# Forward pass of a hybrid attention and FFN model on 256 tokens

A Trainium2 kernel in Tile, and a series of changes to it. Each change is traced through the code, then its result is given.

The kernel runs 256 tokens of width 1024 as two 128-row halves through FFN, convolution, differential-attention and mixed attention/recurrence blocks. `Stream` loads weight chunks by DMA into three `raw` buffers and splits each piece of up to 1024 columns into a float32r high part on ScalarE and a remainder on VectorE, held in ten `hl` slots for each part. The weight matmuls use three products of high and low parts. Matmul results go to PSUM tags `mm`, `tr` and `acc`, which together fill the eight banks. `Tail` closes each block's output sums for token half 0 and then half 1, while `Bound` applies the residual, the norm and the transposes for the next block. Tile derives every semaphore and slot wait, and `ordered()` ties each compute engine's instructions inside its blocks to the order of the code.

## The inputs

The reference program's inputs, by name, type and shape:

~~~text
x: float32 [1, 256, 1024]
g_norm: float32 [2, 6, 1024]
w_ffn_gate: float32 [2, 2, 1024, 2816]
w_ffn_up: float32 [2, 2, 1024, 2816]
w_ffn_down: float32 [2, 2, 2816, 1024]
w_conv_in: float32 [1, 1024, 3072]
w_conv: float32 [1, 3, 1024]
w_conv_out: float32 [1, 1024, 1024]
g_kv: float32 [1024]
w_kv: float32 [1024, 2048]
w_q: float32 [1, 1024, 1024]
lambda_q1: float32 [1, 64]
lambda_k1: float32 [1, 64]
lambda_q2: float32 [1, 64]
lambda_k2: float32 [1, 64]
g_subln: float32 [1, 128]
w_o: float32 [1, 1024, 1024]
positions_2: int32 [1, 256]
norm1_g_2: float32 [1, 1024]
w_in_2: float32 [1, 1024, 5400]
lb_param_2: float32 [2, 512]
hgrn_norm_g_2: float32 [1, 128]
cmp_pe_k_2: float32 [1, 32, 64]
cmp_pe_v_2: float32 [1, 32, 64]
cmp_w1_k_2: float32 [1, 2048, 256]
cmp_w2_k_2: float32 [1, 256, 64]
cmp_w1_v_2: float32 [1, 2048, 256]
cmp_w2_v_2: float32 [1, 256, 64]
w_br_a_2: float32 [1, 512, 1024]
w_br_b_2: float32 [1, 512, 1024]
w_out_2: float32 [1, 1024, 1024]
norm2_g_2: float32 [1, 1024]
w_ff1_2: float32 [1, 1024, 4096]
w_ff2_2: float32 [1, 4096, 1024]
final_g_2: float32 [1024]
~~~

## The kernel

This version passes the check below. Parts that the changes do not touch are left out, as marked.

~~~python
import math
from contextlib import ExitStack, contextmanager
import numpy as np
import concourse.bass as bass
import concourse.tile as tile
from concourse import mybir
from concourse._compat import with_exitstack
F32 = mybir.dt.float32
F32R = mybir.dt.float32r
BF16 = mybir.dt.bfloat16
I32 = mybir.dt.int32
U8 = mybir.dt.uint8
AF = mybir.ActivationFunctionType
OP = mybir.AluOpType
AX = mybir.AxisListType
P = 128
T = 256
D = 1024
KD = D // P
FT = 22
FT2 = 32
LAG = 8
HB = 13
EPS = 1e-6
NEG = -1e30
LAMBDA_INIT = 0.8 - 0.6 * math.exp(-0.3)
MAGIC = 1.5 * 2.0 ** 23
PI_F = 3.1415925
GELU_C = math.sqrt(2.0 / math.pi)
C_ID, C_NEG, C_TRI, C_UP, C_IND, C_CADD, C_CBIN, C_FREQ, C_HH = 0, 128, 256, 384, 512, 514, 546, 578, 586
C_WC, C_SUB, C_NG, C_PE, C_W2K, C_W2V, C_LAM, C_N = 598, 622, 624, 752, 784, 1040, 1168, 1424
def _two_pi_parts():
    rest, parts = 2.0 * math.pi, []
    for _ in range(3):
        e = 2.0 ** (math.floor(math.log2(rest)) - 7)
        parts.append(math.floor(rest / e) * e)
        rest -= parts[-1]
    return parts + [rest]
TWO_PI_PARTS = _two_pi_parts()
def _consts():
# ... lines 41 to 55 left out
def _plan():
    chunks = []
    pos = {"w": 0, "kv": 0}
    def add(n, w=1024, src="w", side=False):
        for _ in range(n // 2):
            chunks.append((src, pos[src], w, side))
            pos[src] += 1
    def ffn(nf, per, nq=2):
        add(4 * nq, side=True)
        add(LAG * per - 4 * nq)
        for f in range(LAG, nf, 2):
            add(2 * per)
            add(2)
        add(LAG)
    ffn(FT, 2, 1)
    add(8, side=True)
    add(16)
    add(8)
# ... lines 74 to 91 left out
    def __init__(self, c, h, l):
        self.c, self.h, self.l = c, h, l
class Stream:
    RAW = 3
    SLOTS = 10
# ... lines 97 to 110 left out
    def load(self, fine=0):
        while self.loaded < (fine or self.n) and self.loaded < self.RAW + self.n_lo // 2:
            c = self.loaded
            src, i, w, _ = self.chunks[c]
            t = self.raw_pool.tile([P, 2, 1024], F32, name=f"raw{c}", tag="raw")
            ap = self.srcs[src][i]
            if fine:
                for k in range(2):
                    self.nc.sync.dma_start(t[:, k, :w], ap[:, k])
            else:
                self.nc.sync.dma_start(t[:, :, :w], ap)
            self.raw[c] = t
            self.loaded += 1
    def views(self, i, part):
        c, s = divmod(i, 2)
        _, _, w, side = self.chunks[c]
        r, d = self.raw[c], self.parts[i][part]
        if not side:
            return r[:, s, :w], d[:, :w]
        return (r[:, :, s * 512:s * 512 + 512].rearrange("p s (k c) -> p s k c", k=4),
                d.rearrange("p (k s c) -> p s k c", k=4, s=2))
    def hi(self):
        i = self.n_hi
        if i >= 2 * self.n or (i >= self.SLOTS and i - self.SLOTS not in self.free):
            return False
        self.load()
        if i // 2 not in self.raw:
            return False
        self.parts[i] = tuple(self.hl_pool.tile([P, 1024], F32R, name=f"{t}{i}", tag=t) for t in ("wh", "wl"))
        r, h = self.views(i, 0)
        self.nc.scalar.activation(h, r, AF.Copy)
        self.n_hi += 1
        return True
    def lo(self):
        i = self.n_lo
        if i >= self.n_hi:
            return False
        r, h = self.views(i, 0)
        _, l = self.views(i, 1)
        self.nc.vector.tensor_tensor(l, r, h.bitcast(F32), op=OP.subtract)
        self.n_lo += 1
        self.load()
        return True
    def pump(self, n=1):
        for _ in range(n):
            self.hi()
            self.lo()
    def take(self, n=1):
        out = []
        for c in range(self.taken, self.taken + n):
            while self.n_lo < 2 * c + 2:
                k = self.n_lo
                self.pump()
                assert self.n_lo > k, c
            (h0, l0), (h1, l1) = self.parts[2 * c], self.parts[2 * c + 1]
            out.append(Chunk(c, (h0, h1), (l0, l1)))
        self.taken += n
        return out
    def done(self, ch, s=None):
        for k in (0, 1) if s is None else (s,):
            self.free.add(2 * ch.c + k)
@with_exitstack
def tile_model(ctx: ExitStack, tc: tile.TileContext, w, wkv, x_in, gains, cst_in, pos_in, lbp, out):
    nc = tc.nc
    pool = ctx.enter_context(tc.tile_pool(name="sb", bufs=1))
    raw_pool = ctx.enter_context(tc.tile_pool(name="raw", bufs=Stream.RAW))
    hl_pool = ctx.enter_context(tc.tile_pool(name="hl", bufs=Stream.SLOTS))
    psum = ctx.enter_context(tc.tile_pool(name="ps", bufs=2, space=bass.MemoryType.PSUM))
    uid = [0]
    def sb(shape, tag, dt=F32, bufs=1):
        uid[0] += 1
        return pool.tile(shape, dt, name=f"{tag}_{uid[0]}", tag=tag, bufs=bufs)
    def ps(tag, n=512):
        uid[0] += 1
        return psum.tile([P, n], F32, name=f"{tag}_{uid[0]}", tag=tag)
    def bcast(src, off, n):
        return bass.AP(tensor=src.tensor, offset=src.offset + off, ap=[[0, P], [1, n]])
    st = Stream(nc, raw_pool, hl_pool, {"w": w, "kv": wkv})
    g0 = sb([1, D], "gain", bufs=2)
    nc.gpsimd.dma_start(g0, gains[0:1, :])
    x = sb([P, 2, D], "x")
    nc.sync.dma_start(x[:, 0], x_in[0:P, :])
    cst = sb([P, C_LAM], "cst")
    nc.scalar.dma_start(cst[:, :P], cst_in[:, :P])
    ident = cst[:, C_ID:C_ID + P]
    ones = sb([1, P], "ct")
    nc.vector.memset(ones, 1.0)
    half = sb([P, 8], "half")
    nc.vector.memset(half, -0.5)
    warm = sb([P, 1], "warm")
    nc.scalar.activation(warm, half[:, :1], AF.Silu)
    wc = cst[:, C_WC:C_WC + 24].rearrange("p (k j) -> p k j", j=3)
    def gain_load(i):
        g = sb([P, D], "gain", bufs=2)
        nc.sync.dma_start(g, bcast(gains, i * D, D))
        return g
    def rsqrt(ss, n, tag):
        k = ss.shape[-1]
        v = sb([P, k], tag + "v", bufs=2)
        r = sb([P, k], tag + "r", bufs=2)
        nc.vector.tensor_scalar(v, ss, 1.0 / n, EPS, op0=OP.mult, op1=OP.add)
        nc.gpsimd.tensor_tensor(r, v, half[:, :k], op=OP.pow)
        return r
    class Bound:
# ... lines 215 to 225 left out
        def pre(self, n):
            return self.g[1][:, n * 512:(n + 1) * 512]
        def prep(self):
            for i in range(2):
                self.prep1(i)
        def prep1(self, i):
            if self.ids[i] is not None and self.g[i] is None:
                self.g[i] = gain_load(self.ids[i])
        def square(self, src, n, key):
            if n == 0:
                self.ss[key] = sb([P, 2], "ss", bufs=2)
            junk = sb([P, 512], "junk", BF16)
            nc.scalar.activation(junk, src, AF.Square, accum_out=self.ss[key][:, n:n + 1])
# ... lines 239 to 261 left out
        def c2(self, tb):
            if self.ids[0] is None:
                return
            r = self.r[tb]
            for n in range(2):
                c = slice(n * 512, (n + 1) * 512)
                nc.vector.scalar_tensor_tensor(x[:, tb, c], self.t[tb][:, c], r, x[:, tb, c], op0=OP.mult, op1=OP.add)
                self.square(x[:, tb, c], n, tb)
# ... lines 270 to 277 left out
        def gain(self, tb, n):
            c = slice(n * 512, (n + 1) * 512)
            nc.vector.tensor_tensor(self.xn[tb][:, c], x[:, tb, c], self.pre(n), op=OP.mult)
        def scale(self, tb, n):
            c = slice(n * 512, (n + 1) * 512)
            nc.vector.tensor_scalar(self.xn[tb][:, c], self.xn[tb][:, c], self.r[tb], None, op0=OP.mult)
        def c3a(self, tb):
            self.xn[tb] = sb([P, D], "tmp", bufs=2)
            for n in range(2):
                self.gain(tb, n)
                if self.ids[0] is not None:
                    self.root(tb, n)
        def c3b(self, tb):
            self.scale(tb, 0)
            self.scale(tb, 1)
        def c3(self, tb):
            self.c3a(tb)
            self.c3b(tb)
        def fill(self, tb):
            if self.kind is None:
                return
            if tb == 0:
                self.xt = XT(self.kind)
            self.xt.fill(tb, self.xn[tb])
    class XT:
        def __init__(self, kind):
            if kind == "xt":
                self.h = sb([P, KD, T], "xth", F32R)
                self.l = sb([P, KD, T], "xtl", F32R)
                self.tiles = None
            else:
                self.tiles = [(htile(), htile()) for _ in range(KD // 2)]
        def H(self, k, tb=None):
            v = self.h[:, k] if self.tiles is None else self.tiles[k // 2][0][:, k % 2]
            return v if tb is None else v[:, tb * P:(tb + 1) * P]
        def L(self, k, tb=None):
            v = self.l[:, k] if self.tiles is None else self.tiles[k // 2][1][:, k % 2]
            return v if tb is None else v[:, tb * P:(tb + 1) * P]
        def fill(self, tb, xn):
            cs = slice(tb * P, (tb + 1) * P)
            for hf in range(2):
                pt = ps("tr")
                for j in range(4):
                    k = hf * 4 + j
                    nc.tensor.transpose(pt[:, j * P:(j + 1) * P], xn[:, k * P:(k + 1) * P], ident)
                if self.tiles is None:
                    ks = slice(hf * 4, hf * 4 + 4)
                    v = pt.rearrange("p (k t) -> p k t", k=4)
                    nc.scalar.activation(self.h[:, ks, cs], v, AF.Copy)
                    nc.vector.tensor_tensor(self.l[:, ks, cs], v, self.h[:, ks, cs].bitcast(F32), op=OP.subtract)
                else:
                    for j in range(2):
                        h, l = (t[:, :, cs] for t in self.tiles[hf * 2 + j])
                        v = pt[:, j * 2 * P:(j + 1) * 2 * P].rearrange("p (k t) -> p k t", k=2)
                        nc.scalar.activation(h, v, AF.Copy)
                        nc.vector.tensor_tensor(l, v, h.bitcast(F32), op=OP.subtract)
    def mm(o, a, b, start, stop):
        nc.tensor.matmul(o, lhsT=a, rhs=b, start=start, stop=stop)
    def ws_piece(o, ch, s, xt, ks=range(KD)):
        ks = list(ks)
        wh, wl = ch.h[s], ch.l[s]
        for i, k in enumerate(ks):
            c = slice(k * P, (k + 1) * P)
            mm(o, wh[:, c], xt.H(k), i == 0, False)
            mm(o, wh[:, c], xt.L(k), False, False)
            mm(o, wl[:, c], xt.H(k), False, i == len(ks) - 1)
    def xs_mm(o, ah, al, bh, bl, start, stop):
        mm(o, ah, bh, start, False)
        mm(o, al, bh, False, False)
        mm(o, ah, bl, False, stop)
    def row(acc, tb, n, h, ch, s, start, stop):
        t = slice(tb * P, (tb + 1) * P)
        c = slice(n * 512, (n + 1) * 512)
        xs_mm(acc(tb, n), h[0][:, t], h[1][:, t], ch.h[s][:, c], ch.l[s][:, c], start, stop)
    def new_acc():
        t = [ps("acc", D).rearrange("p (t c) -> p t c", t=2) for _ in range(2)]
        return lambda tb, n: t[n][:, tb]
    last = {}
    def split(dst, src):
        last["act"] = nc.scalar.activation(dst[:, 0], src, AF.Copy).ins
        last["dve"] = nc.vector.tensor_tensor(dst[:, 1], src, dst[:, 0].bitcast(F32), op=OP.subtract).ins
    class Order:
        def __init__(self):
            self.at = 0
            self.prev = {}
        def mark(self, keep):
            traced = nc.cur_bb.bb.instructions
            for i in traced[self.at:]:
                if i.engine not in (nc.tensor.engine, nc.scalar.engine, nc.vector.engine, nc.gpsimd.engine):
                    continue
                if keep and i.engine in self.prev:
                    tc.add_manual_dep(
# ... lines 370 to 376 left out
    def ordered():
        order.mark(False)
        yield
        order.mark(True)
    def later(f):
        with tc.issue_after(last["act"]), tc.issue_after(last["dve"]):
            f()
    def htile():
        return sb([P, 2, T], "h", F32R, bufs=HB)
    def stage_ab(bd, evac, nq=2):
        xt = bd.xt
        chunks = st.take(2 * nq)
        with ordered():
            for tb in range(2):
                for q in range(nq):
                    o = ps("mm")
                    for i in range(2):
                        ch = chunks[2 * q + i]
                        if tb == 0 and q == nq - 1 and i == 1:
                            bd.fill(1)
                            st.pump(2)
                        oo = o[:, i * 256:(i + 1) * 256]
# ... lines 399 to 418 left out
    def relu_tok(stg):
        def f(q, tb, o):
            h = sb([P, 4, P], "h", F32, bufs=HB)
            ev = sb([P, D], "ev", bufs=2)
            nc.scalar.activation(ev[:, :512], o, AF.Relu)
            nc.vector.scalar_tensor_tensor(h.rearrange("p f t -> p (f t)"), o, 0.0, ev[:, :512], op0=OP.max, op1=OP.mult)
            stg[q, tb] = h
        return f
    def copy_tok(stg):
        def f(q, tb, o):
            h = sb([P, 4, P], "h", F32, bufs=HB)
            nc.scalar.activation(h.rearrange("p f t -> p (f t)"), o, AF.Copy)
            stg[q, tb] = h
        return f
    def ab_T(stg, per_q, f0, n=2):
        o = ps("tr").rearrange("p (s t) -> p s t", s=2)
        for i in range(n):
            q, j = divmod(f0 + i, per_q)
            for tb in range(2):
                nc.tensor.transpose(o[:, i, tb * P:(tb + 1) * P], stg[q, tb][:, j], ident)
        return o
    def ffn_evac(o):
        ev = sb([P, 4, T], "ev", bufs=2)
        s, hf = ev[:, 0], ev[:, 1]
        nc.scalar.activation(s, o[:, 0], AF.Silu)
        nc.vector.tensor_tensor(hf, s, o[:, 1], op=OP.mult)
        h = htile()
        split(h, hf)
        return h[:, 0], h[:, 1]
    def relu_evac(o):
# ... lines 449 to 451 left out
        nc.scalar.activation(s, o, AF.Relu)
        nc.vector.scalar_tensor_tensor(hf, o, 0.0, s, op0=OP.max, op1=OP.mult)
        h = htile()
        split(h, hf)
        return h[:, 0], h[:, 1]
    class Tail:
        def __init__(self, hs, chunks, acc, first, bd):
            self.hs, self.chunks, self.acc, self.first, self.bd = hs, chunks, acc, first, bd
            self.n = len(hs)
        def row(self, tb, i):
            last = i == self.n - 1
            for n in range(2):
                row(self.acc, tb, n, self.hs[i], self.chunks[i // 2], i % 2, self.first and i == 0, last)
                if last:
                    self.bd.c1(tb, self.acc(tb, n), n)
            if tb:
                st.done(self.chunks[i // 2], i % 2)
        def lead(self):
            with ordered():
                for i in range(self.n - 1):
                    self.row(0, i)
                    st.pump()
        def close(self, at=None, ahead=0):
            bd, n = self.bd, self.n
            at = n - 1 if at is None else at
            with ordered():
                for i in range(at, n):
                    self.row(0, i)
                rows = list(range(ahead, n - 1))
                for i in rows[:2]:
                    self.row(1, i)
                st.hi()
                bd.c2(0)
                bd.c3a(0)
                st.hi()
                st.lo()
                bd.c3b(0)
                for i in rows[2:4]:
                    self.row(1, i)
                    st.hi()
                    st.lo()
                for i in rows[4:]:
                    self.row(1, i)
                    st.hi()
                st.lo()
                bd.fill(0)
                self.row(1, n - 1)
                st.hi()
                st.lo()
                bd.c2(1)
                bd.c3a(1)
                st.lo()
                bd.c3b(1)
                while st.lo():
                    pass
    def tail(hs, chunks, acc, first, bd):
        t = Tail(hs, chunks, acc, first, bd)
        t.lead()
        t.close()
    def ffn(bd, nf, per, out_bd, hooks, nq=2):
        stg = {}
        stage_ab(bd, (silu_tok if per == 2 else relu_tok)(stg), nq)
        xt = bd.xt
        evac = ffn_evac if per == 2 else relu_evac
        acc = new_acc()
        na = 4 * nq // per
        pq = 4 // per
        hs = [None] * nf
        late = list(range(0, na, 2))
        def ab_pair(f0):
            o = ab_T(stg, pq, f0)
            for i in range(2):
                h = htile()
                split(h, o[:, i])
                hs[f0 + i] = (h[:, 0], h[:, 1])
        pend = []
        for f in range(na, nf):
            with ordered():
                o = ps("mm").rearrange("p (s t) -> p s t", s=2)
                for g in range(per):
# ... lines 532 to 534 left out
                    ch, s = pend.pop(0)
                    ws_piece(o[:, g], ch, s, xt)
                    st.pump()
                    st.done(ch, s)
# ... lines 539 to 556 left out
        tail(hs[nf - LAG:], st.take(LAG // 2), acc, False, out_bd)
    def conv(bd, out_bd):
        stg = {}
        stage_ab(bd, copy_tok(stg))
        xt = bd.xt
        got = {}
        def get(p):
            n = q = p // 2
            if q not in got:
                if n < 4:
                    got[n] = ab_T(stg, 4, 2 * n)
                else:
                    o = got[n] = ps("mm").rearrange("p (s t) -> p s t", s=2)
                    ch = st.take()[0]
                    for s in range(2):
                        ws_piece(o[:, s], ch, s, xt)
                        st.pump()
                        st.done(ch, s)
                    if n == 4:
                        nc.scalar.activation(u2, o[:, 0], AF.Copy)
            return u2 if p == 8 else got[q][:, p % 2]
        u2 = sb([P, T], "u2")
        zs = [None] * KD
# ... lines 580 to 597 left out
        acc = new_acc()
        tail(zs, st.take(4), acc, True, out_bd)
    def section(o, xt, tb, chunks, n, at=None):
        for k in range(KD):
            if at and k in at:
                at[k]()
            ch = chunks[k // 4]
            c = slice((k % 2) * n, (k % 2 + 1) * n)
            s = (k // 2) % 2
            xs_mm(o[:, :n], xt.H(k, tb), xt.L(k, tb), ch.h[s][:, c], ch.l[s][:, c], k == 0, k == KD - 1)
    def finish(chunks, n=2):
        for ch in chunks:
            st.done(ch)
            st.pump(n)
    b0 = Bound(None, 1.0, None)
    st.load(1)
    nc.sync.dma_start(x[:, 1], x_in[P:, :])
    st.load()
    g0b = [ps("acc", D)[:, :512] for _ in range(2)]
    for n in range(2):
        mm(g0b[n], ones, g0[:, n * 512:(n + 1) * 512], True, True)
    b0.pre = lambda n: g0b[n]
    with ordered():
        b0.c0(0)
        b0.c3(0)
        st.pump(1)
        st.pump(1)
        b0.c0(1)
        b0.fill(0)
        b0.c3(1)
        st.pump(2)
    def small_constants():
        nc.scalar.dma_start(cst[:, P:C_HH + 4], cst_in[:, P:C_HH + 4])
        nc.scalar.dma_start(cst[:, C_WC:], cst_in[:, C_WC:C_LAM])
# ... lines 632 to 638 left out
        nc.vector.tensor_tensor(lam_p, lam_v[:, :, 0], lam_v[:, :, 1], op=OP.mult)
        nc.vector.tensor_reduce(lam_s, lam_p, axis=AX.X, op=OP.add)
        lam_e = sb([P, 2], "lame")
        nc.scalar.activation(lam_e, lam_s, AF.Exp)
        nc.vector.tensor_tensor(neglam, lam_e[:, 1:2], lam_e[:, 0:1], op=OP.subtract)
        nc.vector.tensor_scalar(neglam, neglam, -LAMBDA_INIT, None, op0=OP.add)
# ... lines 645 to 651 left out
        turns = sb([P, 2, 8], "turns")
        nc.vector.tensor_scalar(turns, ang, 1.0 / (2.0 * math.pi), MAGIC, op0=OP.mult, op1=OP.add)
        nc.vector.tensor_scalar(turns, turns, MAGIC, None, op0=OP.subtract)
        for c in TWO_PI_PARTS:
            nc.vector.scalar_tensor_tensor(ang, turns, -c, ang, op0=OP.mult, op1=OP.add)
        nc.vector.tensor_scalar(ang, ang, -PI_F, PI_F, op0=OP.max, op1=OP.min)
        nc.scalar.activation(sin, ang, AF.Sin)
        nc.scalar.activation(cos, ang, AF.Sin, scale=0.5)
# ... lines 660 to 672 left out
    b1, b2, b3, b4 = Bound(1, 0.5, 2), Bound(3, 1.0, 4), Bound(5, 0.5, 6), Bound(7, 0.5, 8, "h")
    ffn(b0, FT, 2, b1, {8: lambda: later(small_constants), 14: b1.prep}, nq=1)
    conv(b1, b2)
    ffn(b2, FT, 2, b3, {14: b3.prep})
    kvb = Bound(None, 1.0, 12)
    def kv_gain():
        kvb.prep1(1)
    def kv_pre():
        with ordered():
            for tb in range(2):
                kvb.c0(tb)
                kvb.c3(tb)
    def kv_fill():
        for tb in range(2):
            kvb.fill(tb)
# ... lines 688 to 691 left out
    def v_part(s, tb):
        if tb == 0:
            vch[s] = st.take(2)
        o = ps("mm")
        section(o, kvt, tb, vch[s], 512)
        nc.scalar.activation(v[:, tb, s * 512:(s + 1) * 512], o, AF.Copy)
        if tb:
            finish(vch[s])
# ... lines 700 to 703 left out
    opair_t = [sb([P, 2, 4, P], "gain", bufs=2) for _ in range(2)]
    opairs = {i: opair_t[i // 2][:, i % 2] for i in range(4)}
    def att_kq(h):
        ch = st.take()[0]
        o = ps("mm").rearrange("p (s t) -> p s t", s=2)
        ws_piece(o[:, 0], ch, 0, kvt)
        st.pump(1)
        ws_piece(o[:, 1], ch, 1, qx)
        st.done(ch)
        kq = sb([P, 2, T], "opair", bufs=2)
        nc.scalar.activation(kq[:, 0], o[:, 0], AF.Copy)
        nc.scalar.activation(kq[:, 1], o[:, 1], AF.Copy, scale=0.125)
        st.pump(1)
        return kq
    def att_scores(h, kq):
        sc = ps("acc", D).rearrange("p (c k) -> p c k", c=2)
        for c in range(2):
            r = slice(c * 64, c * 64 + 64)
            mm(sc[:, c, 0:256], kq[r, 1, P:], kq[r, 0], True, True)
            mm(sc[:, c, 256:384], kq[r, 1, :P], kq[r, 0, :P], True, True)
        return sc
    def att_soft(h, sc):
        ev = sb([P, D], "ev", bufs=2)
        dg = sc[:, :, 128:384].rearrange("p c (a k) -> p c a k", a=2)
        nc.vector.tensor_tensor(dg, dg, negm[:, None, None, :].to_broadcast([P, 2, 2, P]), op=OP.add)
        nm = sb([P, 4], "nm", bufs=2)
        p = ev[:, :768].rearrange("p (c k) -> p c k", c=2)
        sm = sb([P, 4], "sm", bufs=2)
        spans = (slice(0, 256), slice(256, 384))
        for i, sp in enumerate(spans):
            nc.vector.tensor_reduce(nm[:, 2 * i:2 * i + 2], sc[:, :, sp], axis=AX.X, op=OP.max, negate=True)
        for i, sp in enumerate(spans):
            for c in range(2):
                q = 2 * i + c
                nc.scalar.activation(p[:, c, sp], sc[:, c, sp], AF.Exp, bias=nm[:, q:q + 1], accum_out=sm[:, q:q + 1])
        r = sb([P, 4], "smr", bufs=2)
        nc.vector.reciprocal(r, sm)
        rl = sb([P, 4], "rl", bufs=2)
        nc.vector.tensor_scalar(rl, r, neglam, None, op0=OP.mult)
        at = sb([P, D], "tmp", bufs=2)
        for i, sp in enumerate(spans):
            nc.vector.tensor_scalar(p[:, 1, sp], p[:, 1, sp], rl[:, 2 * i + 1:2 * i + 2], None, op0=OP.mult)
            nc.vector.scalar_tensor_tensor(at[:, sp], p[:, 0, sp], r[:, 2 * i:2 * i + 1], p[:, 1, sp],
                                           op0=OP.mult, op1=OP.add)
        return at
    def att_T(h):
        pt = ps("tr")
        a = aa[h]
        for j in range(3):
            nc.tensor.transpose(pt[:, j * P:(j + 1) * P], a[:, j * P:(j + 1) * P], ident)
        nc.scalar.activation(a[:, 384:768], pt[:, :384], AF.Copy)
    def att_av(h):
        aT = aa[h][:, 384:768]
        o = ps("tr")
        hc = slice(h * P, (h + 1) * P)
        mm(o[:, 0:P], aT[:, 256:], v[:, 0, hc], True, True)
        mm(o[:, P:2 * P], aT[:, 0:P], v[:, 0, hc], True, False)
        mm(o[:, P:2 * P], aT[:, P:2 * P], v[:, 1, hc], False, True)
        i = h % 2 * 2
        ss = sb([P, 2], "oss", bufs=2)
        junk = sb([P, T], "junk", BF16)
        for b in range(2):
            c = slice(b * P, (b + 1) * P)
            nc.scalar.activation(junk[:, c], o[:, c], AF.Square, accum_out=ss[:, b:b + 1])
        r = rsqrt(ss, P, "ro")
        nc.vector.tensor_tensor(opairs[h // 2][:, i:i + 2], o[:, :T].rearrange("p (a b) -> p a b", a=2),
                                r[:, :, None].to_broadcast([P, 2, P]), op=OP.mult)
    oxb = {}
    def att_out(pr):
# ... lines 773 to 783 left out
    for h in range(8):
        if h in (5, 6):
            v_part(1, h - 5)
        kq = att_kq(h)
        if h == 7:
            att_out(0)
            att_out(1)
            b5.prep()
        if h >= 2:
            att_T(h - 2)
        sc = att_scores(h, kq)
        if h >= 2:
            att_av(h - 2)
        aa[h] = att_soft(h, sc)
    acc0 = [ps("mm") for _ in range(2)]
    acc1 = []
    def acc(tb, n):
        if tb and not acc1:
            acc1.extend(ps("acc", D)[:, :512] for _ in range(2))
        return (acc0, acc1)[tb][n]
    wo = Tail([None] * KD, st.take(4), acc, True, b5)
    def outs(pr):
        for k in (2 * pr, 2 * pr + 1):
            wo.hs[k] = tuple(t[:, k % 2] for t in oxb[pr])
    outs(0)
    outs(1)
    with ordered():
        wo.row(0, 0)
        wo.row(0, 1)
        att_T(6)
        wo.row(0, 2)
        att_av(6)
        wo.row(0, 3)
        att_T(7)
        wo.row(1, 0)
        st.pump()
        att_av(7)
        att_out(2)
        outs(2)
        wo.row(1, 1)
        wo.row(0, 4)
        att_out(3)
        outs(3)
        wo.row(0, 5)
        st.pump()
    wo.close(at=6, ahead=2)
    b6 = Bound(11, 0.5, 13)
    ffn(b5, FT, 2, b6, {14: b6.prep})
# ... lines 832 to 834 left out
    hd = bq[:, :, :1280].rearrange("p t (h d) -> p t h d", d=64)
    hv = lambda t: t.rearrange("p (h c) -> p h c", h=4)
    def rope(vw, tb, shape):
        ix = (slice(None), tb) + (None,) * (len(shape) - 2) + (slice(None),)
        c = cos[ix].to_broadcast(shape)
        s = sin[ix].to_broadcast(shape)
        n = len(shape) - 1
        t1 = vw[(slice(None),) * n + (slice(0, 8),)]
# ... lines 843 to 852 left out
    def proj(dst, tb, chs, n, at=None):
        o = ps("mm")
        section(o, xt, tb, chs, n, at)
        nc.scalar.activation(dst, o[:, :n], AF.Copy)
# ... lines 857 to 873 left out
    def dup_T(tb, starts):
        du = sb([P, 4, 2, 64], "opair", bufs=2)
        for i, h in enumerate(starts):
            nc.vector.tensor_copy(du[:, 2 * i:2 * i + 2], hd[:, tb, h:h + 2, None, :].to_broadcast([P, 2, 2, 64]))
        pt = ps("tr")
        for j in range(4):
            nc.tensor.transpose(pt[:, j * P:(j + 1) * P], du[:, j].rearrange("p a d -> p (a d)"), ident)
        return hv(pt)
# ... lines 882 to 924 left out
    CM = 66
# ... lines 926 to 980 left out
    def cmp_scores(tb, g):
        cs = slice(tb * P, (tb + 1) * P)
        o = ps("tr")
        for i in range(2):
            mm(o[:, 32 * i:32 * i + 32], qkT(2 * g + i)[:, cs], kcT[:, g].rearrange("p e c -> p (e c)"), True, True)
        ov = o[:, :64].rearrange("p (h c) -> p h c", h=4)[:, :, :15]
        ca = cst[:, C_CADD + 16 * tb:C_CADD + 16 * tb + 15]
# ... lines 988 to 990 left out
        mx = sb([P, 4], "pcm")
        nc.vector.tensor_tensor(t_, ov, ca[:, None, :].to_broadcast([P, 4, 15]), op=OP.add)
        nc.vector.tensor_reduce(mx, t_, axis=AX.X, op=OP.max)
        nc.vector.tensor_tensor(t_, t_, mx[:, :, None].to_broadcast([P, 4, 15]), op=OP.subtract)
        nc.scalar.activation(t_, t_, AF.Exp)
        nc.vector.tensor_tensor(pc[:, :, :15], t_, cb[:, None, :].to_broadcast([P, 4, 15]), op=OP.mult)
        nc.vector.tensor_reduce(ssum[:, tb, 4 * g:4 * g + 4, 0], pc[:, :, :15], axis=AX.X, op=OP.add)
    def cmp_T(tb, g):
        pt = ps("tr")
        nc.tensor.transpose(pt[:, :P], pcs[(2 * tb + g) % 2].rearrange("p h c -> p (h c)"), ident)
        t_ = sb([P, P], "pcT", bufs=2)
        nc.scalar.activation(t_, pt[:, :P], AF.Copy)
        pcT[tb, g] = t_
    def weight(co, tb, h, n, b0_, b1_):
        nc.vector.tensor_scalar(co, ssum[:, tb, h:h + n, b0_:b1_], 1e-30, None, op0=OP.max)
        nc.vector.reciprocal(co, co)
        gv = gates[:, tb].rearrange("p (h b) -> p h b", b=3)[:, h:h + n, b0_:b1_]
        nc.vector.tensor_tensor(co, co, gv, op=OP.mult)
    def cmp_av(tb, g):
        o = ps("tr")
        mm(o[:, :T], pcT[tb, g], vc[:, g], True, True)
        co = sb([P, 4, 1], "coc", bufs=2)
        weight(co, tb, 4 * g, 4, 0, 1)
        t_ = sb([P, 4, 64], "ct", bufs=1)
        nc.vector.tensor_tensor(t_, o[:, :T].rearrange("p (h d) -> p h d", h=4), co.to_broadcast([P, 4, 64]), op=OP.mult)
        y = yb[tb][:, T * g:T * g + T].rearrange("p (h d) -> p h d", h=4)
        nc.vector.tensor_tensor(y, y, t_, op=OP.add)
    pp, pT, avp = {}, {}, {}
    def nsa_scores(i):
        tb, h = divmod(i, 8)
        g = h // 4
        nk = (tb + 1) * P
        r = slice((h % 2) * 64, (h % 2) * 64 + 64)
        cs = slice(tb * P, (tb + 1) * P)
        sc = ps("acc", D).rearrange("p (b c) -> p b c", b=2)
        for b_ in range(2):
            mm(sc[:, b_, :nk], qkT(h // 2)[r, cs], qkT(4 + 2 * b_ + g)[r, :nk], True, True)
        return sc
    def nsa_soft(i, sc):
        tb, h = divmod(i, 8)
        nk = (tb + 1) * P
        dg = sc[:, :, nk - P:nk]
        nc.vector.tensor_tensor(dg, dg, negm[:, None, :].to_broadcast([P, 2, P]), op=OP.add)
        nm = sb([P, 2], "nnm", bufs=2)
        nc.vector.tensor_reduce(nm, sc[:, :, :nk], axis=AX.X, op=OP.max, negate=True)
        p = sb([P, 2, T], "h", bufs=HB)
        for b_ in range(2):
            nc.scalar.activation(p[:, b_, :nk], sc[:, b_, :nk], AF.Exp, bias=nm[:, b_:b_ + 1],
                                 accum_out=ssum[:, tb, h, 1 + b_:2 + b_])
        pp[i] = p
    def nsa_T(i):
# ... lines 1042 to 1051 left out
    def nsa_av(i):
# ... lines 1053 to 1062 left out
        if h % 2:
            co = sb([P, 2, 2], "co", bufs=2)
            weight(co, tb, h - 1, 2, 1, 3)
            t_ = sb([P, 2, 2, 64], "ct", bufs=1)
            nc.vector.tensor_tensor(t_, avp[0], co[:, :, :, None].to_broadcast([P, 2, 2, 64]), op=OP.mult)
            y = yb[tb][:, 64 * h - 64:64 * h + 64].rearrange("p (h d) -> p h d", h=2)
            nc.vector.tensor_tensor(y, t_[:, :, 0], t_[:, :, 1], op=OP.add)
# ... lines 1070 to 1075 left out
        def part(tb, dst=dst, box=box):
            if tb == 0:
                box["c"] = st.take(2)
            proj(dst[:, tb], tb, box["c"], 512)
            if tb:
                finish(box["c"])
            else:
                st.pump(2)
        fill += [lambda part=part: part(0), lambda part=part: part(1)]
    at_ = {}
    def at(i, f, *a):
        at_.setdefault(i, []).append((f, a))
# ... lines 1088 to 1112 left out
    def mg_piece():
# ... lines 1114 to 1117 left out
        for s in range(2):
            ws_piece(o[:, s], ch, s, xt)
            if s:
                st.done(ch)
            st.pump(2)
        g_ = sb([P, 2, T], "h", F32, bufs=HB)
        nc.scalar.activation(g_, o, AF.Copy)
        mgs.append(g_)
    hw = sb([P, 2, 1304], "big").rearrange("p a b -> p (a b)")
    kk = hw[:, 0:1024].rearrange("p (t c) -> p t c", t=2)
# ... lines 1128 to 1130 left out
    mx = sb([P, 512], "junk")
    nc.vector.tensor_tensor(mx, lbt[:, 0], lbt[:, 1], op=OP.max)
    nc.vector.tensor_tensor(lbt, lbt, mx[:, None, :].to_broadcast([P, 2, 512]), op=OP.subtract)
    nc.scalar.activation(lbt, lbt, AF.Exp)
    mx = sb([P, 512], "junk")
    nc.vector.tensor_tensor(mx, lbt[:, 0], lbt[:, 1], op=OP.add)
# ... lines 1137 to 1146 left out
    nc.gpsimd.memset(am, 0.0)
    qz = sb([P, 4, 2, P], "ev", bufs=2)
    nc.gpsimd.memset(qz, 0.0)
    ss_ = sb([P, 2, 4, P], "ev", bufs=2)
    S = [ss_[:, 0], ss_[:, 1]]
    dec = sb([P, 2, 4, 2], "dec")
    tri = cst[:, C_TRI:C_TRI + P]
    up = cst[:, C_UP:C_UP + P]
    ind = cst[:, C_IND:C_IND + 2]
    kvp = {}
    def hg_sums(tb):
        o = ps("tr")
        mm(o, tri, af[:, tb], True, True)
        o2 = ps("tr")
        mm(o2, up, af[:, tb], True, True)
        od = ps("acc", D)
        for h in range(4):
            mm(od[:, 2 * h:2 * h + 2], af[:, tb, h * P:(h + 1) * P], ind, True, True)
        nc.scalar.activation(eb, o, AF.Exp)
        nc.scalar.activation(enb, o, AF.Exp, scale=-1.0)
        nc.scalar.activation(erem, o2, AF.Exp)
        nc.scalar.activation(dec[:, tb], od[:, :8].rearrange("p (h c) -> p h c", h=4), AF.Exp)
        nc.vector.tensor_tensor(aq[:, tb], aq[:, tb], eb, op=OP.mult)
        nc.vector.tensor_tensor(enb, kk[:, tb], enb, op=OP.mult)
        nc.vector.tensor_tensor(kk[:, tb], kk[:, tb], erem, op=OP.mult)
    def hg_T(tb):
        for src, dst in ((aq[:, tb], qdT), (enb, kdT)):
            pt = ps("tr")
            for h in range(4):
                nc.tensor.transpose(pt[:, h * P:(h + 1) * P], src[:, h * P:(h + 1) * P], ident)
            nc.scalar.activation(dst, hv(pt), AF.Copy)
            if dst is qdT:
                nc.scalar.activation(qz[:, :, 0, 0:64], hv(pt)[:, :, 0:64], AF.Copy)
                nc.scalar.activation(qz[:, :, 1, 64:], hv(pt)[:, :, 64:], AF.Copy)
    def hg_attn(tb):
        o = hv(ps("tr"))
        for h in range(4):
            mm(o[:, h], kdT[:, h], qdT[:, h], True, True)
        nc.vector.copy_predicated(am, trim, o)
        for c in range(2 - tb):
            o = hv(ps("acc", D)[:, :512])
            r = slice(c * 64, c * 64 + 64)
            for h in range(4):
                mm(o[:, h], kk[r, tb, h * P:(h + 1) * P], av_[r, tb, h * P:(h + 1) * P], True, True)
            kvp[2 * tb + c] = o
    def hg_state(n_):
        sn = S[(n_ + 1) % 2]
        if n_ == 0:
            nc.scalar.activation(sn, kvp[0], AF.Copy)
        else:
            tb, c = divmod(n_, 2)
            for h in range(4):
                nc.vector.scalar_tensor_tensor(sn[:, h], S[n_ % 2][:, h], dec[:, tb, h, c:c + 1], kvp[n_][:, h],
                                               op0=OP.mult, op1=OP.add)
    def hg_out(tb):
        oo = hv(ps("tr"))
        for h in range(4):
            mm(oo[:, h], am[:, h], av_[:, tb, h * P:(h + 1) * P], True, False)
            if tb:
                mm(oo[:, h], qz[:, h, 0], S[0][:, h], False, False)
            mm(oo[:, h], qz[:, h, 1], S[1][:, h], False, True)
        sq = sb([P, 4, P], "junk")
        nc.scalar.activation(sq, oo, AF.Square)
        ssq = sb([P, 4], "hss", bufs=2)
        nc.vector.tensor_reduce(ssq, sq, axis=AX.X, op=OP.add)
        r_ = rsqrt(ssq, P, "rh")
        nc.vector.tensor_tensor(ot, oo, r_[:, :, None].to_broadcast([P, 4, P]), op=OP.mult)
        nc.vector.tensor_tensor(ag[:, tb], ot.rearrange("p h c -> p (h c)"), ag[:, tb], op=OP.mult)
    hg_sums(0)
# ... lines 1216 to 1219 left out
    for tb in range(2):
        gv = hv(ag[:, tb])
        nc.gpsimd.tensor_tensor(gv, gv, ngb[:, None, :].to_broadcast([P, 4, P]), op=OP.mult)
    mg_piece()
    hg_attn(0)
# ... lines 1225 to 1233 left out
    hg_out(1)
    class YX:
        def __init__(self, h, l, off):
            self.h, self.l, self.off = h, l, off
        def H(self, k):
            return self.h[:, k - self.off]
        def L(self, k):
            return self.l[:, k - self.off]
    def y_T(th, tl, tb, src):
        cs = slice(tb * P, (tb + 1) * P)
        pt = ps("tr")
        for j in range(4):
            nc.tensor.transpose(pt[:, j * P:(j + 1) * P], src[:, j * P:(j + 1) * P], ident)
        vv = hv(pt)
        nc.scalar.activation(th[:, :, cs], vv, AF.Copy)
        nc.vector.tensor_tensor(tl[:, :, cs], vv, th[:, :, cs].bitcast(F32), op=OP.subtract)
    yb_h, yb_l = (sb([P, 4, T], "tmp", F32R, bufs=2) for _ in range(2))
    for tb in range(2):
        y_T(yb_h, yb_l, tb, yb[tb])
    while len(mgs) < KD:
        mg_piece()
    for g_ in mgs:
        nc.scalar.activation(g_, g_, AF.Sigmoid)
    brs = st.take(4)
    ya_h, ya_l = sb([P, KD, T], "xth", F32R)[:, :4], sb([P, KD, T], "xtl", F32R)[:, :4]
    ob = [ps("acc", D).rearrange("p (m t) -> p m t", m=4) for _ in range(2)]
    for m in range(KD):
        ws_piece(ob[m // 4][:, m % 4], brs[m // 2], m % 2, YX(yb_h, yb_l, 4), range(4, 8))
        nc.vector.tensor_tensor(mgs[m][:, 1], mgs[m][:, 1], ob[m // 4][:, m % 4], op=OP.mult)
    ms = []
    for m in range(KD):
        o = ps("mm")[:, :T]
        if m == 0:
            for tb in range(2):
                y_T(ya_h, ya_l, tb, ag[:, tb])
        ws_piece(o, brs[m // 2], m % 2, YX(ya_h, ya_l, 0), range(0, 4))
        if m % 2:
            st.done(brs[m // 2])
            st.pump(2)
        ev = sb([P, 4, T], "ev", bufs=2)
        nc.vector.tensor_tensor(ev[:, 0], mgs[m][:, 0], o, op=OP.mult)
        nc.vector.tensor_tensor(ev[:, 2], ev[:, 0], mgs[m][:, 1], op=OP.add)
        h = htile()
        split(h, ev[:, 2])
        ms.append((h[:, 0], h[:, 1]))
    b7.prep()
    acc = new_acc()
    tail(ms, st.take(4), acc, True, b7)
    class Final(Bound):
        def c1(self, tb, acc, n):
            Bound.c1(self, tb, acc, n)
            if n == 0:
                self.t[tb] = sb([P, D], "tmp", bufs=2)
                nc.vector.tensor_tensor(self.t[tb][:, :512], x[:, tb, :512], self.pre(0), op=OP.mult)
        def c3a(self, tb):
            pass
        def c3b(self, tb):
            o, r = self.t[tb], self.r[tb]
            nc.scalar.activation(o[:, :512], o[:, :512], AF.Copy, scale=r)
            nc.vector.scalar_tensor_tensor(o[:, 512:], x[:, tb, 512:], r, self.pre(1), op0=OP.mult, op1=OP.mult)
            nc.scalar.dma_start(out[0, tb * P:(tb + 1) * P, :512], o[:, :512])
            nc.sync.dma_start(out[0, tb * P:(tb + 1) * P, 512:], o[:, 512:])
    b8 = Final(None, 1.0, 15, None)
    ffn(b7, FT2, 1, b8, {20: b8.prep})
_OUT = ((1, T, D), "float32")
def _pack(v):
# ... lines 1300 to 1303 left out
    def put(a):
        nonlocal pos
        w[pos // 2:(pos + len(a)) // 2] = a.reshape(-1, 2, P, 1024).transpose(0, 2, 1, 3)
        pos += len(a)
    def cols(a):
        k, n = a.shape
        return a.reshape(k // P, P, n // P, P).transpose(2, 1, 0, 3).reshape(n // P, P, k)
    def rows(a):
        return a.reshape(a.shape[0] // P, P, a.shape[1])
    def sect(a):
        n = a.shape[1]
        return a.reshape(4, 2, P, n).transpose(0, 2, 1, 3).reshape(4, P, 2 * n)
# ... lines 1316 to 1324 left out
    def glu(l, j):
        ffn([v["w_ffn_gate"][l, j], v["w_ffn_up"][l, j]], v["w_ffn_down"][l, j])
# ... lines 1327 to 1358 left out
    def const(at, a):
        cst[:, at:at + a.shape[-1]] = a
# ... lines 1361 to 1381 left out
def kernel(**inputs):
# ... lines 1383 to 1387 left out
    for name, a in arrays.items():
        feeds[f"in_{name}_dram"] = a
        args.append(nc.dram_tensor(f"in_{name}_dram", a.shape, mybir.dt.from_np(a.dtype), kind="ExternalInput").ap())
    args.append(nc.dram_tensor("out_0_dram", _OUT[0], mybir.dt.from_np(np.dtype(_OUT[1])), kind="ExternalOutput").ap())
# ... lines 1392 to 1396 left out
~~~

## The check

Each version is built for the chip and then run in the instruction-level simulator with its race detector on. The run must end, and the outputs must be finite and agree with the reference within bounds. A version can fail by a data race (a PSUM bank conflict among them), a semaphore race, a deadlock, NaN or inf, wrong values, a read of memory that it has not written, or a refusal by the build. The simulator fills memory that was never written with NaN and refuses most reads of bytes that still belong to an earlier tile. Tile gives a tile its slot at its first write; tiles of one tag take their slots in the order in which the code first writes them, while other ready work may be reordered; a deadlock over slots is found when the kernel is built.

## Change 1, to the kernel above

~~~diff
--- before.py
+++ after.py
@@ -1184,7 +1184,7 @@
             mm(o[:, h], kdT[:, h], qdT[:, h], True, True)
         nc.vector.copy_predicated(am, trim, o)
         for c in range(2 - tb):
-            o = hv(ps("acc", D)[:, :512])
+            o = hv(ps("acc"))
             r = slice(c * 64, c * 64 + 64)
             for h in range(4):
                 mm(o[:, h], kk[r, tb, h * P:(h + 1) * P], av_[r, tb, h * P:(h + 1) * P], True, True)
@@ -1256,10 +1256,10 @@
         nc.scalar.activation(g_, g_, AF.Sigmoid)
     brs = st.take(4)
     ya_h, ya_l = sb([P, KD, T], "xth", F32R)[:, :4], sb([P, KD, T], "xtl", F32R)[:, :4]
-    ob = [ps("acc", D).rearrange("p (m t) -> p m t", m=4) for _ in range(2)]
+    ob = [ps("acc").rearrange("p (m t) -> p m t", m=2) for _ in range(4)]
     for m in range(KD):
-        ws_piece(ob[m // 4][:, m % 4], brs[m // 2], m % 2, YX(yb_h, yb_l, 4), range(4, 8))
-        nc.vector.tensor_tensor(mgs[m][:, 1], mgs[m][:, 1], ob[m // 4][:, m % 4], op=OP.mult)
+        ws_piece(ob[m // 2][:, m % 2], brs[m // 2], m % 2, YX(yb_h, yb_l, 4), range(4, 8))
+        nc.vector.tensor_tensor(mgs[m][:, 1], mgs[m][:, 1], ob[m // 2][:, m % 2], op=OP.mult)
     ms = []
     for m in range(KD):
         o = ps("mm")[:, :T]
~~~

The change cuts the `acc` tiles in `hg_attn` from 1024 to 512 columns and splits `ob` from two four-piece tiles into four two-piece tiles. Two things are to be checked: whether every product reading `ob[0]` and `ob[1]` precedes the first writes of `ob[2]` and `ob[3]` in the two `acc` slots, and whether each `kvp` tile stays whole in 512 columns until `hg_state` reads it.

`ob[m // 2][:, m % 2]` puts pieces 0 and 1 in `ob[0]`, 2 and 3 in `ob[1]`, 4 and 5 in `ob[2]`, 6 and 7 in `ob[3]`. Tag `acc` has two slots. `ob[2]` is first written by the `ws_piece` of m = 4, and the last reader of `ob[0]` is the `tensor_tensor` of m = 1. `ob[3]` at m = 6 waits in the same way for the product of m = 3. A product needs only its own piece and `mgs[m]`, never a later piece, so both of these slot waits point to an earlier iteration and no circle forms. The two pieces of a tile share a bank, but piece two opens after piece one has closed, because accesses to one bank of a tile stay in code order.

In `hg_attn`, `hv` splits 512 columns into four heads of 128, and the four matmuls write all of them, each with start and stop set. `hg_state` reads exactly `kvp[0]` or `kvp[n_][:, h]`, inside those columns. The number and order of `acc` tiles in this section are unchanged, and a slot is released only after its tile's last reader, so each `kvp` tile is whole when it is read.

Verdict: it passes the check.

Result: the version passed the check.

## Change 2, on top of change 1

~~~diff
--- before.py
+++ after.py
@@ -180,9 +180,9 @@
     def sb(shape, tag, dt=F32, bufs=1):
         uid[0] += 1
         return pool.tile(shape, dt, name=f"{tag}_{uid[0]}", tag=tag, bufs=bufs)
-    def ps(tag, n=512):
+    def ps(tag):
         uid[0] += 1
-        return psum.tile([P, n], F32, name=f"{tag}_{uid[0]}", tag=tag)
+        return psum.tile([P, 512], F32, name=f"{tag}_{uid[0]}", tag=tag, bufs=4 if tag == "acc" else 2)
     def bcast(src, off, n):
         return bass.AP(tensor=src.tensor, offset=src.offset + off, ap=[[0, P], [1, n]])
     st = Stream(nc, raw_pool, hl_pool, {"w": w, "kv": wkv})
@@ -350,8 +350,8 @@
         c = slice(n * 512, (n + 1) * 512)
         xs_mm(acc(tb, n), h[0][:, t], h[1][:, t], ch.h[s][:, c], ch.l[s][:, c], start, stop)
     def new_acc():
-        t = [ps("acc", D).rearrange("p (t c) -> p t c", t=2) for _ in range(2)]
-        return lambda tb, n: t[n][:, tb]
+        t = [ps("acc") for _ in range(4)]
+        return lambda tb, n: t[2 * tb + n]
     last = {}
     def split(dst, src):
         last["act"] = nc.scalar.activation(dst[:, 0], src, AF.Copy).ins
@@ -474,33 +474,30 @@
         def close(self, at=None, ahead=0):
             bd, n = self.bd, self.n
             at = n - 1 if at is None else at
+            rows = list(range(ahead, n))
             with ordered():
                 for i in range(at, n):
                     self.row(0, i)
-                rows = list(range(ahead, n - 1))
-                for i in rows[:2]:
-                    self.row(1, i)
+                self.row(1, rows[0])
                 st.hi()
                 bd.c2(0)
                 bd.c3a(0)
-                st.hi()
+                bd.c3b(0)
+                for i in rows[1:5]:
+                    self.row(1, i)
+                    if i < rows[4]:
+                        st.hi()
                 st.lo()
-                bd.c3b(0)
-                for i in rows[2:4]:
-                    self.row(1, i)
-                    st.hi()
-                    st.lo()
-                for i in rows[4:]:
-                    self.row(1, i)
-                    st.hi()
                 st.lo()
                 bd.fill(0)
+                for i in rows[5:-1]:
+                    st.hi()
+                    self.row(1, i)
+                st.lo()
+                st.lo()
                 self.row(1, n - 1)
-                st.hi()
-                st.lo()
                 bd.c2(1)
                 bd.c3a(1)
-                st.lo()
                 bd.c3b(1)
                 while st.lo():
                     pass
@@ -613,7 +610,7 @@
     st.load(1)
     nc.sync.dma_start(x[:, 1], x_in[P:, :])
     st.load()
-    g0b = [ps("acc", D)[:, :512] for _ in range(2)]
+    g0b = [ps("acc") for _ in range(2)]
     for n in range(2):
         mm(g0b[n], ones, g0[:, n * 512:(n + 1) * 512], True, True)
     b0.pre = lambda n: g0b[n]
@@ -716,26 +713,28 @@
         st.pump(1)
         return kq
     def att_scores(h, kq):
-        sc = ps("acc", D).rearrange("p (c k) -> p c k", c=2)
+        sc = [ps("acc") for _ in range(2)]
         for c in range(2):
             r = slice(c * 64, c * 64 + 64)
-            mm(sc[:, c, 0:256], kq[r, 1, P:], kq[r, 0], True, True)
-            mm(sc[:, c, 256:384], kq[r, 1, :P], kq[r, 0, :P], True, True)
+            mm(sc[c][:, 0:256], kq[r, 1, P:], kq[r, 0], True, True)
+            mm(sc[c][:, 256:384], kq[r, 1, :P], kq[r, 0, :P], True, True)
         return sc
     def att_soft(h, sc):
         ev = sb([P, D], "ev", bufs=2)
-        dg = sc[:, :, 128:384].rearrange("p c (a k) -> p c a k", a=2)
-        nc.vector.tensor_tensor(dg, dg, negm[:, None, None, :].to_broadcast([P, 2, 2, P]), op=OP.add)
+        for c in range(2):
+            dg = sc[c][:, 128:384].rearrange("p (a k) -> p a k", a=2)
+            nc.vector.tensor_tensor(dg, dg, negm[:, None, :].to_broadcast([P, 2, P]), op=OP.add)
         nm = sb([P, 4], "nm", bufs=2)
         p = ev[:, :768].rearrange("p (c k) -> p c k", c=2)
         sm = sb([P, 4], "sm", bufs=2)
         spans = (slice(0, 256), slice(256, 384))
-        for i, sp in enumerate(spans):
-            nc.vector.tensor_reduce(nm[:, 2 * i:2 * i + 2], sc[:, :, sp], axis=AX.X, op=OP.max, negate=True)
-        for i, sp in enumerate(spans):
-            for c in range(2):
+        for c in range(2):
+            for i, sp in enumerate(spans):
                 q = 2 * i + c
-                nc.scalar.activation(p[:, c, sp], sc[:, c, sp], AF.Exp, bias=nm[:, q:q + 1], accum_out=sm[:, q:q + 1])
+                nc.vector.tensor_reduce(nm[:, q:q + 1], sc[c][:, sp], axis=AX.X, op=OP.max, negate=True)
+            for i, sp in enumerate(spans):
+                q = 2 * i + c
+                nc.scalar.activation(p[:, c, sp], sc[c][:, sp], AF.Exp, bias=nm[:, q:q + 1], accum_out=sm[:, q:q + 1])
         r = sb([P, 4], "smr", bufs=2)
         nc.vector.reciprocal(r, sm)
         rl = sb([P, 4], "rl", bufs=2)
@@ -799,7 +798,7 @@
     acc1 = []
     def acc(tb, n):
         if tb and not acc1:
-            acc1.extend(ps("acc", D)[:, :512] for _ in range(2))
+            acc1.extend(ps("acc") for _ in range(2))
         return (acc0, acc1)[tb][n]
     wo = Tail([None] * KD, st.take(4), acc, True, b5)
     def outs(pr):
@@ -1022,7 +1021,7 @@
         nk = (tb + 1) * P
         r = slice((h % 2) * 64, (h % 2) * 64 + 64)
         cs = slice(tb * P, (tb + 1) * P)
-        sc = ps("acc", D).rearrange("p (b c) -> p b c", b=2)
+        sc = ps("acc").rearrange("p (b c) -> p b c", b=2)
         for b_ in range(2):
             mm(sc[:, b_, :nk], qkT(h // 2)[r, cs], qkT(4 + 2 * b_ + g)[r, :nk], True, True)
         return sc
@@ -1159,7 +1158,7 @@
         mm(o, tri, af[:, tb], True, True)
         o2 = ps("tr")
         mm(o2, up, af[:, tb], True, True)
-        od = ps("acc", D)
+        od = ps("acc")
         for h in range(4):
             mm(od[:, 2 * h:2 * h + 2], af[:, tb, h * P:(h + 1) * P], ind, True, True)
         nc.scalar.activation(eb, o, AF.Exp)
~~~

The change gives tag `acc` four 512-column buffers instead of two 1024-column ones, splits its users accordingly, and reorders `Tail.close`. Two things are to be checked: whether `close` issues each remaining `row(1, i)` exactly once for `ahead` 0 and 2, with weight slots freed before `st.hi` refills them, and whether simultaneously live `acc` tiles never exceed four, from `new_acc` through `att_scores` to `kvp`.

Every `Tail` has n = 8. With `ahead` 0, `rows` is 0 to 7: `close` issues row 0, then `rows[1:5]` = 1 to 4, `rows[5:-1]` = 5 and 6, then row 7. With `ahead` 2, `rows` is 2 to 7: row 2, then 3 to 6, an empty slice, then row 7; `wo.row(1, 0)` and `wo.row(1, 1)` stand earlier. Each row occurs once. Once `i` has reached `self.SLOTS`, `hi` returns False unless `i - self.SLOTS` is in `free`, and `done` is called after the row's matmuls, so each refill waits on matmuls already in the code.

The banks are 4 for `acc`, 2 for `tr` and 2 for `mm`: eight. `new_acc` needs four tiles, one sum per bank. `att_scores` takes two per head, so head h+2 waits for the `Exp` reads of head h, which come before it. `od` is read inside `hg_sums`, and `kvp` has three tiles, so at most four live there. `acc1` has two tiles, `ob` four. Scores use 384 columns per tile, and `nsa_scores` at most 2 × 256, each half a single matmul that starts and stops, so all fit 512 columns.

Verdict: it passes the check.

Result: the version passed the check.

## Change 3, to the kernel above

~~~diff
--- before.py
+++ after.py
@@ -1022,7 +1022,7 @@
         nk = (tb + 1) * P
         r = slice((h % 2) * 64, (h % 2) * 64 + 64)
         cs = slice(tb * P, (tb + 1) * P)
-        sc = ps("acc", D).rearrange("p (b c) -> p b c", b=2)
+        sc = ps("acc").rearrange("p (b c) -> p b c", b=2)
         for b_ in range(2):
             mm(sc[:, b_, :nk], qkT(h // 2)[r, cs], qkT(4 + 2 * b_ + g)[r, :nk], True, True)
         return sc
@@ -1159,7 +1159,7 @@
         mm(o, tri, af[:, tb], True, True)
         o2 = ps("tr")
         mm(o2, up, af[:, tb], True, True)
-        od = ps("acc", D)
+        od = ps("acc")
         for h in range(4):
             mm(od[:, 2 * h:2 * h + 2], af[:, tb, h * P:(h + 1) * P], ind, True, True)
         nc.scalar.activation(eb, o, AF.Exp)
~~~

The change allocates 512 columns instead of 1024 for the score tile in `nsa_scores` and for `od` in `hg_sums`. Two things are to be checked: whether both `b_` halves of `sc`, each `nk` wide, fit side by side in 512 columns, and whether the second matmul's start flag in that shared bank leaves the first half's finished scores intact for `nsa_soft`.

`nk = (tb + 1) * P` is 128 or 256. The rearranged 512-column tile gives each `b_` half 256 columns, so the halves occupy 0 to 255 and 256 to 511 and fill one 2 KiB bank at most. For `tb` 0 only the first 128 columns of each half are written, and `nsa_soft` reads only `:nk` and `nk - P:nk`, so it touches no unwritten column. `od` is written and read in columns 0 to 7 only.

Each half is finished by a single matmul with start and stop both True. The second start falls in the same bank as the first half. The Trainium skill, "PSUM — Partial Sum Buffer", states that such a flag clears the bank's written bits and leaves the data in place. No later matmul accumulates onto the first half, so its cleared bits have no effect. The first operation of `nsa_soft`, the `tensor_tensor` on `dg`, covers both halves and therefore follows both matmuls. The reduce and the two `Exp` reads follow it through `dg` and `nm`. The same holds for the four separate column pairs of `od`.

Verdict: it passes the check.

Result: the version passed the check.

## Change 4, on top of change 2

~~~diff
--- before.py
+++ after.py
@@ -180,9 +180,9 @@
     def sb(shape, tag, dt=F32, bufs=1):
         uid[0] += 1
         return pool.tile(shape, dt, name=f"{tag}_{uid[0]}", tag=tag, bufs=bufs)
-    def ps(tag):
+    def ps(tag, n=512):
         uid[0] += 1
-        return psum.tile([P, 512], F32, name=f"{tag}_{uid[0]}", tag=tag, bufs=4 if tag == "acc" else 2)
+        return psum.tile([P, n], F32, name=f"{tag}_{uid[0]}", tag=tag)
     def bcast(src, off, n):
         return bass.AP(tensor=src.tensor, offset=src.offset + off, ap=[[0, P], [1, n]])
     st = Stream(nc, raw_pool, hl_pool, {"w": w, "kv": wkv})
~~~

The change restores the `n` parameter of `ps` and drops its `bufs` argument, so every tag, `acc` included, takes the `bufs=2` of `psum`. Two things are to be checked: whether the four `new_acc` tiles can each obtain a slot when first written while earlier ones still accumulate, and whether the two `sc` tiles of one head are released by `att_soft` before the next `att_scores` writes.

`new_acc` makes four `acc` tiles, and `t[2 * tb + n]` gives halves 0 and 1 two each. The first `ffn` has 22 rows, of which `tail` receives only the last 8, with `first` False. No matmul in that tail sets start, so all four sums are opened before it and are closed inside it. The tag now has two slots. `t[0]` and `t[1]` are written first and take both; they are held until `c1` reads them after the last row of half 0. `t[2]`, the third to be written, finds no slot.

Without `t[2]` no half-1 row can run, and a down-weight piece is released only after its half-1 row reads it. `_plan` gives 7 × 2 + 8 = 22 such pieces, and `hl` has 10 slots. The last row of half 0 therefore never gets its weights, `c1` never runs, and `t[0]` is never released. The circle is closed.

The `sc` pair of a head also fills both slots, but `att_soft` reads it without needing any later tile. That place forms no circle, and it comes after this FFN.

Verdict: it deadlocks.

Result: the version deadlocked.

~~~text
DeadlockException: Deadlock detected!
Tile gain_170_2750 (needed by I-2751, InstDMACopy from kernel.py::205) is waiting for a slot of tag 'gain' of pool 'sb' (bufs=2); all of that tag's slots are held by gain_90_1304, gain_91_1306.
Tile acc_39_309 (needed by I-883, InstMatmult from kernel.py::335) is waiting for a slot of tag 'acc' of pool 'ps' (bufs=2); all of that tag's slots are held by acc_37_307, acc_38_308.
Tile raw18_1033 (needed by I-1034, InstDMACopy from kernel.py::121) is waiting for a slot of tag 'raw' of pool 'raw' (bufs=3); all of that tag's slots are held by raw15_869, raw16_909, raw17_968.
If the tiles on a line above must be live at the same time, raise bufs= for their tag or give some of them another tag.
  line 1391, in kernel: with tile.TileContext(nc) as tc:
~~~
